# A change to a kernel

A Trainium2 kernel in raw Bass. Each change is traced through the code before it is run; then its result is given, and at the end why.

## The inputs

From the reference program:

~~~python
D_MODEL = 1024
BATCH = 1
SEQ = 512
DEPTH = 1
N_META = 16
HEAD_DIM = 64
SWA_Q_HEADS = D_MODEL // (2 * HEAD_DIM)
SWA_KV_HEADS = max(SWA_Q_HEADS // 4, 1)
SWA_GROUP = SWA_Q_HEADS // SWA_KV_HEADS
FOX_HEADS = D_MODEL // (2 * HEAD_DIM)
SWA_Q_W = SWA_Q_HEADS * HEAD_DIM
SWA_KV_W = SWA_KV_HEADS * HEAD_DIM
FOX_W = FOX_HEADS * HEAD_DIM
D_MIX = SWA_Q_W + FOX_W
OFF_QA = SWA_Q_W
OFF_KA = OFF_QA + SWA_KV_W
OFF_VA = OFF_KA + SWA_KV_W
OFF_QB = OFF_VA + FOX_W
OFF_KB = OFF_QB + FOX_W
OFF_VB = OFF_KB + FOX_W
D_PROJ = OFF_VB + FOX_HEADS
WINDOW = 128
BLOCK = 128
N_BUCKETS = 32
MAX_DISTANCE = 128
D_FF = -(-8 * D_MODEL // (3 * 256)) * 256
EPS = 1e-6
NEG_INF = -1e30
DEPTH_2 = 2
CONF_WIDTH = 512
CONF_KERNEL = 31
SC_WIDTH = 512
SC_KERNEL = 3
MLA_HEADS = 8
QK_NOPE = 64
QK_ROPE = 32
V_HEAD = 64
Q_LORA = 384
KV_LORA = 256
MLA_WIDTH = MLA_HEADS * V_HEAD
ROPE_THETA = 10000.0
Q_BLOCK = 128
N_BRANCH = 3
LN_EPS = 1e-5
RMS_EPS = 1e-6
ADA_SCALE = 0.5
def setup_inputs(seed=0):
    out = dict(first_inputs(seed))
    for name, value in second_inputs(seed + 1).items():
        if name != "x":
            out[name + "_2"] = value
    return out
def setup_inputs(seed=0):
    import zlib
    import numpy as np
    out = dict(_drawn_inputs(seed))
    spreads = {}
    factors = {'sinks': 8.0,
     'b_ada_2': 4.742,
     'conv_a_w_2': 3.335,
     'conv_a_b_2': 8.0,
     'ln_a_g_2': 8.0,
     'ln_a_b_2': 8.0,
     'w_a_out_2': 3.112,
     'q_norm_g_2': 8.0,
     'kv_norm_g_2': 8.0,
     'w_uq_2': 8.0,
     'w_ukv_2': 5.327,
     'w_c_out_2': 5.282}
    for name, (base, spread) in spreads.items():
        noise = np.random.default_rng([zlib.crc32(name.encode()), seed]).standard_normal(out[name].shape)
        drawn = base * np.exp(spread * noise) if base else spread * noise
        out[name] = __import__('jax').numpy.asarray(drawn.astype(out[name].dtype))
    for name, factor in factors.items():
        out[name] = (out[name] * factor).astype(out[name].dtype)
    return out
~~~

## The kernel

This version passes the check below. Parts that the changes do not touch are left out, as marked.

~~~python
import math
from contextlib import ExitStack
import numpy as np
import concourse.bass as bass
from concourse import mybir
ALU = mybir.AluOpType
ACT = mybir.ActivationFunctionType
AX = mybir.AxisListType
F32 = mybir.dt.float32
F32R = mybir.dt.float32r
I32 = mybir.dt.int32
P = 128
T = 512
NM = 16
D = 1024
KD = D // P
DH = 64
HEADS = 8
FF = 2816
KF = FF // P
NB = T // P
# ... lines 22 to 31 left out
SLOT = 2048
NBUF = 3
# ... lines 34 to 56 left out
    def add(self, k=1):
        self.n += k
    def val(self, extra=0):
        return self.base + (self.n + extra)
class Fills:
    def __init__(self, base0=0, base1=0):
        self.f = [Tally(base0), Tally(base1)]
    def take(self, b):
        self.f[b].add()
        return self.f[b].val()
class Chain:
    def __init__(self, eng, sem, base=0):
        self.eng, self.sem, self.base, self.n = eng, sem, base, 0
    def mark(self, ins):
        ins.then_inc(self.sem, 1)
        self.n += 1
        return self.n
    def need(self, mark):
# ... lines 75 to 81 stand in the diff
SQ1, SQ2 = 5 * KD, 5 + 2 * KC + EARLY + KD
SPREADS1 = 5
SQUARES2 = 5 + KC + KD + 2
NORM1, NORM2 = 5, 7
# ... lines 86 to 92 stand in the diff
Q2_TILES, QA_TILES, OF_TILES = 2, 4, 8
DENSE_STEPS = KD * (Q2_TILES + QA_TILES) + 4 * OF_TILES
FIRST_STEPS = 7
def dense_until(j):
    return FIRST_STEPS + -(-(j + 1) * (DENSE_STEPS - FIRST_STEPS) // BATCHES)
def dense_step(i):
    n1 = KD * (Q2_TILES + QA_TILES)
# ... lines 100 to 129 left out
def program(nc, a, out):
    ctx = ExitStack()
    with ctx:
# ... lines 133 to 143 left out
        def sem(name):
            return ctx.enter_context(nc.semaphore(name))
        h = sb("h", [P, KD, T])
        o_xh = at[0]
        Xh1 = sb("Xh1", [P, KD, NM + T], F32R)
        Xh = sb_at("Xh", [P, KD, T], F32R, o_xh)
        o_xl = at[0]
        Xl1 = sb("Xl1", [P, KD, NM + T], F32R)
        Xf1 = sb_at("Xf1", [P, KD, NM + T], F32, o_xl)
# ... lines 153 to 155 left out
        w_raw = sb("w_raw", [P, NBUF, SLOT])
        w_lo = sb_at("w_lo", [P, NBUF, SLOT], F32R, o_wlo)
        o_whi = at[0]
        w_hi = sb("w_hi", [P, NBUF, SLOT], F32R)
# ... lines 160 to 200 left out
        Vm = sb("Vm", [P, 640])
# ... lines 202 to 224 left out
        metaT = sb("metaT", [P, KD, NM])
# ... lines 226 to 234 left out
        act = sb("act", [P, KF, T], offset=R0)
# ... lines 236 to 240 left out
        sgate = sb_at("sgate", [P, 2, T], F32, R0 + KF * 4 * T + 4 * D)
        ada_prod = sb("ada_prod", [P, D], offset=R0 + KF * 4 * T)
# ... lines 243 to 280 left out
        moving = (o_xh, o_xl, o_yb, o_yc, o_cg, o_pc, o_ring, *o_fox, R0 + 4 * T * (KF + KD))
# ... lines 282 to 284 left out
        ps = ctx.enter_context(nc.psum_tensor("ps", [P, 8 * T], F32))
        def bank(b, n=T, p0=0, p1=P, c0=0):
            return ps[p0:p1, b * T + c0:b * T + c0 + n]
# ... lines 288 to 290 left out
        def sum_banks(L, c):
            return (3, 4) if c == 0 else (0, 1) if L + 1 < LAYERS else (2, 5)
        def spread_banks(L, c):
            return (B_O, B_ST) if c == 0 else (0, 1) if L + 1 < LAYERS else (3, 4)
        LAT_BANK = (2, 3, 4, 5, 0, 6)
        VC_BANK = (4, 5, 0, 1)
        consts_in = sem("consts_in")
# ... lines 298 to 303 stand in the diff
        w_landed = [sem(f"w_landed{i}") for i in range(NBUF)]
        w_hi_done = sem("w_hi_done")
        w_lo_done = sem("w_lo_done")
        tile_full = sem("tile_full")
        slot_done = sem("slot_done")
        bank_read = [sem("bank_read0"), sem("bank_read1")]
        sq_ready = sem("sq_ready")
# ... lines 311 to 343 left out
        v_read = sem("v_read")
# ... lines 345 to 350 left out
        brow_done = sem("brow_done")
# ... lines 352 to 400 left out
        def _(sp):
            for i in range(4):
                sp.dma_start(h[:, 2 * i:2 * i + 2, :], a["xT"][:, 2 * i:2 * i + 2, :]).then_inc(x_in[i], 16)
            def load(g):
                sp.dma_start(w_raw[:, g % NBUF, :], a["w"][g, :, :]).then_inc(w_landed[g % NBUF], 16)
            for g in range(N_SLOTS):
                if g >= NBUF:
                    sp.wait_ge(slot_done, g - NBUF + 1)
# ... lines 409 to 416 left out
        def _(pool):
            pool.dma_start(ident[:, :], a["ident"]).then_inc(first_in, 16)
            pool.dma_start(vec1[:, :], a["vec1"]).then_inc(first_in, 16)
            for i, pad in enumerate((Vm[:, :], PTm[:, :, :], Ka[0][DH:P, :], Ka[1][0:DH, :], Kb[DH:P, :, :])):
# ... lines 421 to 444 left out
            pool.wait_ge(brow_done, 1)
# ... lines 446 to 463 left out
            pool.wait_ge(slot_done, S_OW + 1)
# ... lines 465 to 497 left out
        def _(pe):
            def wait_fill(fills, b, lag=0):
# ... lines 500 to 502 left out
                fills.take(b)
            def mm3(o_, whi, wlo, xhi, xlo, start, stop):
                nc.tensor.matmul(o_, whi, xhi, start=start, stop=False)
                nc.tensor.matmul(o_, whi, xlo, start=False, stop=False)
                return nc.tensor.matmul(o_, wlo, xhi, start=False, stop=stop)
# ... lines 508 to 512 left out
            def w(g, c0, n=P):
                return w_hi[:, g % NBUF, c0:c0 + n], w_lo[:, g % NBUF, c0:c0 + n]
            def pair_tile(g, j, fills, xwait=None, xh=Xh[:, :, :], xl=Xl[:, :, :], lag=0):
                wait_fill(fills, j, lag)
                for k in range(KD):
# ... lines 518 to 520 left out
                    last = mm3(bank(j), whi, wlo, xh[:, k, :], xl[:, k, :], k == 0, k == KD - 1)
                return last
            def pair_slot(g, fills, xwait=None):
                split_ready(g)
                for j in range(2):
                    last = pair_tile(g, j, fills, xwait if j == 0 else None)
                    last.then_inc(tile_full if j == 0 else slot_done, 1)
# ... lines 528 to 560 left out
            def joined(k, half, cut=HALF):
                c = slice(cut, NM + T) if half else slice(0, cut)
                return Xh1[:, k, c], Xl1[:, k, c]
            def keys_tile(g, j):
                wait_fill(fills, j)
                for k in range(KD):
# ... lines 567 to 569 left out
                    for half in range(2):
                        last = mm3(bank(2 * j + half, HALF), whi, wlo, *joined(k, half), k == 0, k == KD - 1)
                last.then_inc(tile_full if j == 0 else slot_done, 1)
# ... lines 573 to 585 left out
            for b in range(2):
                fills.take(b)
            for k in range(KD):
                pe.wait_ge(lo_done, k + 1)
                split_ready(0, k // 2)
                for j in range(2):
                    whi, wlo = w(0, k * 2 * P + j * P)
                    for half in range(2):
                        n = HC if half else NM + HC
                        last = mm3(bank(2 * j + half, n), whi, wlo, *joined(k, half, NM + HC), k == 0, k == KD - 1)
                    if k == KD - 1:
                        last.then_inc(tile_full if j == 0 else slot_done, 1)
            pe.wait_ge(wf_split, 1)
            pe.wait_ge(meta_rt, 1)
            for half in range(2):
                for k in range(KD):
                    last = mm3(bank(B_O + half, HALF, 0, 8), wf_hi[:, k, :], wf_lo[:, k, :], *joined(k, half),
                               k == 0, k == KD - 1)
            last.then_inc(logits_full, 1)
            pe.wait_ge(va_copied, 1)
            for t in range(NB):
                nc.tensor.transpose(bank(4, P, c0=P * t), va[:, NM + t * P:NM + (t + 1) * P], ident[:, :])
            nc.tensor.transpose(bank(5, P, 0, NM), va[:, 0:NM], ident[:, :]).then_inc(va_turned, 1)
# ... lines 609 to 617 stand in the diff
                    if g == 3 and t % 2 == 0:
                        pe.wait_ge(bank_read[t // 2], fills.f[t // 2].val())
                    for kk in range(4):
                        k = 4 * (g - 3) + kk
                        whi, wlo = w(g, kk * T, T)
# ... lines 623 to 638 stand in the diff
                pair_tile(5, j, fills, None, Xh1[:, :, NM:NM + T], Xl1[:, :, NM:NM + T], 1 - j
                          ).then_inc(tile_full if j == 0 else slot_done, 1)
            def buffer(j, c0, n, p1=P):
                return ps[0:p1, 2 * T * (1 + j % 2) + c0:2 * T * (1 + j % 2) + c0 + n]
            def fox_scores(j):
                hd = batch_head(j)
# ... lines 645 to 671 left out
            def transposes(j):
# ... lines 673 to 678 left out
                for m_, (b, k) in enumerate(batch_turned(j)):
                    kk = k if j < FOX_BATCHES else k - max(b - 1, 0)
                    c = r0_of[b] + P * kk + (NM if j < FOX_BATCHES or kk else 0)
                    last = nc.tensor.transpose(buffer(j, 2 * P + P * m_, P), Pr[:, j % 2, c:c + P], ident[:, :])
                last.then_inc(t_full, 1)
            def values(j):
# ... lines 685 to 692 left out
                for e in range(2):
# ... lines 694 to 696 left out
                    both = head[:, first:second + 1:second - first, :]
                    heads.append((cols, head, both))
                for e, (cols, head, both) in enumerate(heads):
                    nc.tensor.matmul(both, Vm[:, cols], pair(PTm[:, e, :]), start=True, stop=False)
                m_ = 0
                while m_ < len(turned):
# ... lines 703 to 706 left out
                    for e, (cols, head, both) in enumerate(heads):
                        last = nc.tensor.matmul(both if n == 2 else head[:, b, :], V[:, k, cols],
# ... lines 709 to 714 left out
            def dense(until):
                nonlocal done
                for i in range(done, until):
# ... lines 718 to 721 left out
                    if g < S_OF:
                        whi, wlo = w(g, k * 2 * P + j * P)
                        xh, xl = Xh1[:, k, NM:NM + T], Xl1[:, k, NM:NM + T]
# ... lines 725 to 729 left out
                    last = mm3(bank(tile % 2), whi, wlo, xh, xl, k == 0, k == n - 1)
                    if k == n - 1:
                        last.then_inc(slot_done if j == (1 if g < S_OF else 3) else tile_full, 1)
                done = until
            def window_step(k, tiles):
                pe.wait_ge(o_lo, 4 + k + 1)
                for j in tiles:
# ... lines 737 to 739 left out
                    last = mm3(bank(j), whi, wlo, oh[4 + k], ol[4 + k], k == 0, k == 3)
                    if k == 3:
                        last.then_inc(slot_done if j == 3 else tile_full, 1)
# ... lines 743 to 770 left out
            for j in range(4):
                pe.wait_ge(bank_read[j % 2], fills.f[j % 2].val(-1))
                fills.take(j % 2)
                for k in range(4):
                    whi, wlo = w(S_OW + 1, k * T + j * P)
                    last = mm3(bank(j), whi, wlo, oh[4 + k], ol[4 + k], k == 0, k == 3)
                last.then_inc(slot_done if j == 3 else tile_full, 1)
            def two_slots(g, ready, b0, norm=None):
                split_ready(g)
                for k in range(KD):
# ... lines 781 to 783 left out
                    for i in range(4):
# ... lines 785 to 789 left out
                        last = mm3(bank(b0 + i), whi, wlo, Xh[:, k, :], Xl[:, k, :], k == 0, k == KD - 1)
                        if k == KD - 1:
                            last.then_inc(tile_full if i % 2 == 0 else slot_done, 1)
# ... lines 793 to 801 left out
            for g in range(S_GU + 2, S_DOWN):
                split_ready(g)
                for j in range(2):
                    pe.wait_ge(bank_read[j], fills.f[j].val(-1))
                    fills.take(j)
                    for k in range(KD):
                        whi, wlo = w(g, k * 2 * P + j * P)
                        last = mm3(bank(2 * ((g - S_GU) % 2) + j), whi, wlo, Xh[:, k, :], Xl[:, k, :],
                                   k == 0, k == KD - 1)
                    last.then_inc(tile_full if j == 0 else slot_done, 1)
# ... lines 812 to 818 left out
            def down_slot(q):
                g = S_DOWN + q
                split_ready(g)
                def product(kk, j):
                    r = 2 * (q % 2) + kk
                    whi, wlo = w(g, kk * D + j * P)
                    return mm3(bank(j), whi, wlo, act_h[:, r, :], act_l[:, r, :],
                               q == 0 and kk == 0, q == KF // 2 - 1 and kk == 1)
                if q < KF // 2 - 1:
                    for kk in range(2):
                        pe.wait_ge(al_done, 2 * q + kk + 1)
                        for j in (4, 5, 7, 0, 1, 2, 6, 3):
                            if q == 0 and kk == 0:
                                down_bank(j)
                            last = product(kk, j)
                    last.then_inc(slot_done, 1)
                else:
                    pe.wait_ge(al_done, 2 * q + 2)
                    for c in range(2):
                        cs = slice(HC * c, HC * (c + 1))
                        for j in range(KD):
# ... lines 840 to 845 left out
                            for kk in range(2):
                                r = 2 * (q % 2) + kk
                                whi, wlo = w(g, kk * D + j * P)
                                last = mm3(bank(j, HC), whi, wlo, act_h[:, r, cs], act_l[:, r, cs],
                                           c == 1 and kk == 0, kk == 1)
                            last.then_inc(slot_done if c == 1 and j == KD - 1 else tile_full, 1)
# ... lines 852 to 870 left out
            for q in range(KF // 2):
                down_slot(q)
            for b in range(2):
                fills.take(b)
# ... lines 875 to 914 left out
            for L in range(LAYERS):
# ... lines 916 to 920 left out
                for b in range(2):
                    fills.take(b)
# ... lines 923 to 925 left out
                for c in range(2):
                    cs = slice(HC * c, HC * (c + 1))
                    for k in range(KD):
# ... lines 929 to 942 left out
                        for i in range(4):
# ... lines 944 to 946 left out
                            last = mm3(bank(2 + i, HC, c0=HC * c), whi, wlo, Xh[:, k, cs], Xl[:, k, cs],
                                       k == 0, k == KD - 1)
                            if c == 1 and k == KD - 1:
                                last.then_inc(tile_full if i % 2 == 0 else slot_done, 1)
                split_ready(G + 2)
                for j in range(2):
                    fills.f[j].add(2)
                    for k in range(KD):
                        whi, wlo = w(G + 2, k * 2 * P + j * P)
                        last = mm3(bank(LAT_BANK[4 + j]), whi, wlo, Xh[:, k, :], Xl[:, k, :], k == 0, k == KD - 1)
                    last.then_inc(tile_full if j == 0 else slot_done, 1)
# ... lines 958 to 962 left out
                for s in range(2):
# ... lines 964 to 967 left out
                    for j in range(4):
                        wait_fill(fills, j % 2, 0 if s == 0 and j < 2 else 1)
                        for k in range(3):
                            whi, wlo = w(g, k * 4 * P + j * P)
                            last = mm3(bank(j), whi, wlo, lat_h[:, k, :], lat_l[:, k, :], k == 0, k == 2)
                        last.then_inc(slot_done if j == 3 else tile_full, 1)
# ... lines 974 to 976 left out
                for j in range(4):
                    wait_fill(fills, j % 2, 0 if j < 2 else 1)
                    for k in range(2):
                        whi, wlo = w(g, k * 4 * P + j * P)
                        last = mm3(bank(j), whi, wlo, lat_h[:, 3 + k, :], lat_l[:, 3 + k, :], k == 0, k == 1)
                    last.then_inc(tile_full, 1)
                for t in range(NB):
                    wait_fill(fills, t % 2, 1)
                    for k in range(2):
                        whi, wlo = w(g, D + k * T, T)
                        last = mm3(bank(VC_BANK[t]), lat_h[:, 3 + k, t * P:(t + 1) * P], lat_l[:, 3 + k, t * P:(t + 1) * P],
                                   whi, wlo, k == 0, k == 1)
                    last.then_inc(slot_done if t == NB - 1 else tile_full, 1)
# ... lines 990 to 993 left out
                def half_slot(i, j):
                    if j == 0:
                        split_ready(G + (L_A + i))
                    pair_tile(G + (L_A + i), j, fills).then_inc(tile_full if j == 0 else slot_done, 1)
                for hd in range(HEADS):
                    for b in range(NB):
# ... lines 1000 to 1004 left out
                        else:
                            if b == 1:
                                pe.wait_ge(qk_split, HEADS * L + (hd + 1))
                            last = mm3(bank(2 + b, P * (b + 1)), Qh[:, rows], Ql[:, rows], Kh[:, keys], Kl[:, keys],
# ... lines 1009 to 1033 left out
                def y_slot(s, yh, yl, ready, follows=False):
                    split_ready(G + s)
                    for j in range(4):
                        wait_fill(fills, j % 2, 1 if follows or j >= 2 else 0)
                        for k in range(KC):
# ... lines 1039 to 1041 left out
                            last = mm3(bank(j), whi, wlo, yh[:, k, :], yl[:, k, :], k == 0, k == KC - 1)
                        last.then_inc(slot_done if j == 3 else tile_full, 1)
# ... lines 1044 to 1055 left out
                for s in range(4):
# ... lines 1057 to 1060 left out
                    for j in range(2):
                        wait_fill(fills, j)
                        for k in range(KD):
# ... lines 1064 to 1068 left out
                            last = mm3(bank(j), whi, wlo, Xh[:, k, :], Xl[:, k, :], k == 0, k == KD - 1)
                        last.then_inc(tile_full if j == 0 else slot_done, 1)
                for c in range(2):
                    cs = slice(HC * c, HC * (c + 1))
                    for j in range(2):
                        wait_fill(fills, j)
                        for k in range(KD):
# ... lines 1076 to 1085 left out
                            last = mm3(bank(j, HC, c0=HC * c), whi, wlo, Xh[:, k, cs], Xl[:, k, cs], k == 0, k == KD - 1)
                        last.then_inc(slot_done if c == 1 and j == 1 else tile_full, 1)
# ... lines 1088 to 1094 left out
        def _(sc):
            def act_(o_, i_, f, **kw):
                return nc.scalar.activation(o_, i_, f, **kw)
            def slot_hi(g, part=None):
                if g >= N_SLOTS:
                    return
                sc.wait_ge(w_landed[g % NBUF], 16 * (g // NBUF + 1))
                if g >= NBUF:
                    sc.wait_ge(slot_done, g - NBUF + 1)
                c = slice(0, SLOT) if part is None else slice(part * SLOT // 4, (part + 1) * SLOT // 4)
                last = act_(w_hi[:, g % NBUF, c], w_raw[:, g % NBUF, c], ACT.Copy)
# ... lines 1106 to 1113 left out
            def hi(dst, n, k, src=None):
                sc.wait_ge(t_ready, n + 1)
                act_(dst, tmp[:, k % 2, :] if src is None else src, ACT.Copy).then_inc(hi_done, 1)
            def full(tf, g, last):
                if last:
                    sc.wait_ge(slot_done, g + 1)
                else:
                    tf.add()
                    sc.wait_ge(tile_full, tf.val())
            tf = Tally()
            sc.dma_start(metaT[:, :, :], a["metaT"]).then_inc(meta_in, 16)
# ... lines 1125 to 1128 left out
            def bias_rows():
                sc.wait_ge(brow_full, 1)
                act_(brow[:, 0, 0:ROW_W], bank(4, ROW_W), ACT.Copy)
                act_(brow[:, 0, ROW_W:ROW], bank(5, ROW_M), ACT.Copy).then_inc(brow_done, 1)
# ... lines 1133 to 1137 left out
            for j in range(KD):
                sc.wait_ge(x_in[j // 2], 16)
                square(h[:, j, :], j, j)
                if j == 1:
                    sc.wait_ge(meta_in, 32)
                    act_(sqm[:, :, :], metaT[:, :, :], ACT.Square, scale=D ** -0.5).then_inc(meta_sq, 1)
                    act_(wf_hi[:, :, :], wf[:, :, :], ACT.Copy).then_inc(wf_ready, 1)
# ... lines 1145 to 1151 left out
            for j in range(KD):
                hi(Xh1[:, j, :], j, j, Xf1[:, j, :])
            slot_hi(1)
            HALF = (NM + T) // 2
            full(tf, 0, False)
            sc.wait_ge(pads_zero, 5)
            for kv in range(2):
# ... lines 1159 to 1162 left out
                act_(blocks[:, :, P:P + NM], metas, ACT.Copy)
                act_(blocks[:, 0:2, 0:P], bank(0, HC, p0, p1, NM).rearrange("p (b n) -> p b n", n=P), ACT.Copy)
                act_(Ka[kv][r, 2 * (P + NM):3 * (P + NM) - NM], bank(1, P, p0, p1), ACT.Copy)
                last = act_(Ka[kv][r, 3 * (P + NM):KEYS], bank(1, P, p0, p1, P), ACT.Copy)
            last.then_inc(bank_read[0], 1)
            full(tf, 0, True)
            act_(va[:, 0:NM + HC], bank(2, NM + HC), ACT.Copy).then_inc(bank_read[1], 1)
            act_(va[:, NM + HC:NM + T], bank(3, HC), ACT.Copy).then_inc(va_copied, 1)
# ... lines 1171 to 1175 left out
            def keys_read(s, j):
                full(tf, s, j == 1)
                for e in range(2):
                    hd = 4 * (s - 1) + 2 * j + e
                    for half in range(2):
                        last = act_(Kb[0:DH, hd, HALF * half:HALF * (half + 1)],
                                    bank(2 * j + half, HALF, DH * e, DH * (e + 1)), ACT.Copy)
# ... lines 1183 to 1190 left out
            act_(cum[:, :], cum[:, :], ACT.Ln, bias=ones[0:8, 0:1]).then_inc(f_log, 1)
            keys_read(1, 1)
            slot_hi(3)
            keys_read(2, 0)
            keys_read(2, 1)
            slot_hi(4)
# ... lines 1197 to 1205 stand in the diff
                last.then_inc(bank_read[b], 1)
            slot_hi(6)
            sc.wait_ge(rows_out, 1)
            for j in range(2):
                full(tf, 5, j == 1)
                queries_read(2 * j, j)
# ... lines 1212 to 1227 left out
            def turned_copy(j):
# ... lines 1229 to 1233 left out
                act_(PT[:, j % 2, 0:n], ps[:, c + 2 * P:c + 2 * P + n], ACT.Copy)
                act_(PTm[0:NM, j % 2, :], ps[0:NM, c:c + 2 * P], ACT.Copy).then_inc(pt_done, 1)
            def out_hi(i):
                sc.wait_ge(pv_done, 2 * (i + 1))
                if i == 4:
                    sc.wait_ge(slot_done, S_OF)
                act_(oh[i], bank(B_O + i % 2), ACT.Copy).then_inc(o_hi, 1)
            def dense_read(t):
                last = t % 2 == 1 if t < Q2_TILES + QA_TILES else (t - Q2_TILES - QA_TILES) % 4 == 3
                g = S_Q2 + t // 2 if t < Q2_TILES + QA_TILES else S_OF + (t - Q2_TILES - QA_TILES) // 4
                full(tf, g, last)
                if t < Q2_TILES:
                    queries_read(4 + 2 * t, t % 2)
                elif t < Q2_TILES + QA_TILES:
                    act_(Qa[:, t - Q2_TILES, :], bank(t % 2), ACT.Copy, scale=-0.125).then_inc(bank_read[t % 2], 1)
                else:
                    act_(y1[:, t - Q2_TILES - QA_TILES, :], bank(t % 2), ACT.Copy).then_inc(bank_read[t % 2], 1)
# ... lines 1251 to 1268 left out
            for s in range(S_OW, S_GU):
                for j in range(4):
                    full(tf, s, j == 3)
                    n = 4 * (s - S_OW) + j
                    sc.wait_ge(bank_read[j % 2], FILL1[j % 2] - KF - 4 + n // 2)
# ... lines 1274 to 1287 left out
            act_(R[:, :], bank(B_O), ACT.Copy).then_inc(r_copied, 1)
            sc.wait_ge(c_in, 16)
            act_(cact[:, :], cact[:, :], ACT.Silu).then_inc(cact_done, 1)
            def down_hi(q):
                if q >= 2:
                    sc.wait_ge(slot_done, q + (S_DOWN - 1))
                for kk in range(2):
                    act_(act_h[:, 2 * (q % 2) + kk, :], act[:, 2 * q + kk, :], ACT.Copy).then_inc(ah_done, 1)
            f0, f1 = FILL1[0] - KF, FILL1[1] - KF
            for t in range(KF):
# ... lines 1298 to 1302 left out
                if t >= KF - 2:
                    down_hi(t - (KF - 2))
            tf.add(KF)
            sc.wait_ge(bank_read[1], FILL1[1] - 1)
            for q in range(1, KF // 2):
# ... lines 1308 to 1311 left out
            def down_square(j, c):
                cs = slice(HC * c, HC * (c + 1))
                if c == 0:
                    full(tf, SLOTS1 - 1, False)
# ... lines 1316 to 1325 left out
            def down_y(j):
                act_(y[:, j, :], bank(j), ACT.Copy).then_inc(even_y, 1)
# ... lines 1328 to 1364 left out
            assert tf.n == TF1, tf.n
            for L in range(LAYERS):
                G = SLOTS1 + SLOTS2 * L
                tf = Tally(TF1 + TF2 * L)
# ... lines 1369 to 1375 left out
                for k in range(5):
# ... lines 1377 to 1379 left out
                    full(tf, G + k // 2, k % 2 == 1)
                    square(bank(LAT_BANK[k]), nadd + k, k, 3 * P if k < 3 else 2 * P)
                    act_(lat[:, k, :], bank(LAT_BANK[k]), ACT.Copy).then_inc(bank_read[k % 2], 1)
                root(nsum)
                full(tf, G + L_CG, False)
# ... lines 1385 to 1389 left out
                act_(krope[96:P, 0, :], krope[64:96, 0, :], ACT.Copy).then_inc(kpe_both, 1)
                full(tf, G + L_CG, True)
# ... lines 1392 to 1395 left out
                for j in range(2):
                    full(tf, G + (L_CG + 1), j == 1)
# ... lines 1398 to 1403 left out
                def qk_round(hd):
# ... lines 1405 to 1409 left out
                    act_(Qh[:, :], Q[:, hd, :], ACT.Copy)
                    act_(Kh[:, :], K[:, hd, :], ACT.Copy).then_inc(qk_hi, 1)
                for j in range(4):
                    full(tf, G + L_UKV, False)
                    for e in range(2):
                        last = act_(K[0:DH, 2 * j + e, :], bank(j, T, DH * e, DH * (e + 1)), ACT.Copy,
# ... lines 1416 to 1419 left out
                def a_tile(i, j):
                    if j == 0:
                        full(tf, G + (L_A + i), False)
                        if i:
                            sc.wait_ge(bank_read[1], b1 + (13 + i))
                        act_(sig, bank(0), ACT.Sigmoid if i < 4 else ACT.Copy).then_inc(bank_read[0], 1)
                for t in range(NB):
                    full(tf, G + L_UKV, t == NB - 1)
                    act_(Vc[:, t, :], bank(VC_BANK[t]), ACT.Copy).then_inc(bank_read[t % 2], 1)
                    if t == 1:
                        next_hi(L_A + 1)
                for hd in range(HEADS):
# ... lines 1432 to 1441 left out
                    for b in range(NB):
# ... lines 1443 to 1445 left out
                        act_(PTc[hd % 2][:, P * tri(b):P * tri(b + 1)], bank(2 + b, P * (b + 1)), ACT.Copy
# ... lines 1447 to 1451 left out
                for s in range(4, 8):
                    next_hi(L_B + s + 1)
                    full(tf, G + (L_B + s), False)
# ... lines 1455 to 1459 left out
                for s in range(2):
                    next_hi(L_AG + s + 1)
                    for j in range(2):
                        full(tf, G + (L_AG + s), j == 1)
                        act_(ag[:, 2 * s + j, :], bank(j), ACT.Silu).then_inc(bank_read[j], 1)
                def scale_h(j):
                    if L == 0:
                        act_(h[:, j, :], h[:, j, :], ACT.Copy, scale=DEEPNORM_ALPHA).then_inc(h_scaled, 1)
# ... lines 1468 to 1470 left out
                def gate_tile(s, dst, q0, j):
                    full(tf, G + s, j == 1)
# ... lines 1473 to 1506 left out
                for s in range(2):
                    next_hi(L_M + 17 + s)
                    tf.add(3)
                    for j in range(4 * s, 4 * s + 4):
                        sc.wait_ge(t_ready, split0 + (KD + 17 + j + 1))
                        act_(Xh[:, j, :], m[:, j, :], ACT.Copy).then_inc(hi_done, 1)
# ... lines 1513 to 1571 left out
                assert tf.n == TF2, tf.n
        @block.vector
        def _(ve):
            own = Chain(ve, dve_own)
            def tt(o_, a_, b_, op):
                return nc.vector.tensor_tensor(o_, a_, b_, op)
# ... lines 1578 to 1582 left out
            def slot_lo(g, part=None):
# ... lines 1584 to 1587 left out
                last = tt(w_lo[:, g % NBUF, c], w_raw[:, g % NBUF, c], w_hi[:, g % NBUF, c], ALU.subtract)
# ... lines 1589 to 1606 left out
            def inv_root(norm):
                ve.wait_ge(rt_done, norm + 1)
                own.link(nc.vector.reciprocal(R[:, :], R[:, :]))
            def full(tf, g, last):
                if last:
                    ve.wait_ge(slot_done, g + 1)
                else:
                    tf.add()
                    ve.wait_ge(tile_full, tf.val())
# ... lines 1616 to 1630 left out
                else:
                    ve.wait_ge(sq_added, j)
                    tt(acc[:, :], acc[:, :], sq[:, j % 2, :], ALU.add).then_inc(sq_added, 1)
            ve.wait_ge(wf_ready, 1)
            tt(wf_lo[:, :, :], wf[:, :, :], wf_hi[:, :, :], ALU.subtract).then_inc(wf_split, 1)
            ve.wait_ge(first_in, 32)
            ve.wait_ge(meta_rt, 1)
# ... lines 1638 to 1643 stand in the diff
            ve.wait_ge(r_spread, 1)
            for j in range(KD):
                stt(Xf1[:, j, NM:NM + T], h[:, j, :], vec1[:, j:j + 1], bank(5), ALU.mult, ALU.mult).then_inc(t_ready, 1)
                if j:
                    rest(j - 1, 0, Xh1[:, j - 1, :], Xl1[:, j - 1, :], src=Xf1[:, j - 1, :])
                if 1 <= j < 3:
                    slot_lo(0, j + 1)
            rest(KD - 1, 0, Xh1[:, KD - 1, :], Xl1[:, KD - 1, :], src=Xf1[:, KD - 1, :])
            slot_lo(1)
            ve.wait_ge(tables_in, 16 * 3)
            own.link(ts(ntab[:, :], tab[:, :], -1.0, None, ALU.mult))
            nc.vector.tensor_copy(onehot_r[:, :], onehot[:, :])
            wide = ntab[:, :].rearrange("p (h i) -> p h i", i=1).to_broadcast([33, HEADS, REPS])
            own.link(nc.vector.tensor_copy(tabb_hi[:, :, :], wide))
# ... lines 1658 to 1661 left out
            nc.vector.tensor_copy(Vm[0:NM, 0:P], bank(5, P, 0, NM)).then_inc(v_read, 1)
            ve.wait_ge(consts_in, 16 * N_CONST)
            ts(nsink[:, :], sinkb[:, :], -1.0, None, ALU.mult).then_inc(nsink_done, 1)
            slot_lo(2)
            nc.vector.memset(Kb[64:66, :, :], 1.0)
            ve.wait_ge(f_log, 1)
            own.link(stt(fx[:, :], fx[:, :], 0.0, cum[:, :], ALU.min, ALU.subtract))
            every = ones[0:8, 0:1].to_broadcast([8, NM + T])
# ... lines 1670 to 1676 stand in the diff
            ve.wait_ge(pos_in, 16)
            own.link(nc.vector.tensor_copy(R[:, :], pos[:, :]))
            own.link(ts(ang, R[:, :], ropec[:, 0:1], None, ALU.mult))
            own.link(ts(cnt, ang, 1.0 / (2 * math.pi), ropec[:, 1:2], ALU.mult, ALU.add))
            own.link(ts(cnt, cnt, ROUND, None, ALU.add))
            own.link(ts(cnt, cnt, -ROUND, None, ALU.add))
            for part in (TWO_PI_1, TWO_PI_2, TWO_PI_3):
# ... lines 1684 to 1694 stand in the diff
            nc.vector.memset(rope_q[0:DH, :], 1.0).then_inc(ada_done, 1)
            slot_lo(6)
            slot_lo(7)
            def maxima(j):
                k0 = 2 * (j % 2)
                base = 2 * T * (1 + j % 2)
# ... lines 1701 to 1712 left out
            def normed(j):
                k0 = 2 * (j % 2)
                k = slice(k0, k0 + 2)
                if j >= FOX_BATCHES:
                    ve.wait_ge(exp_done, 2 * j + 2)
                    ve.wait_ge(sink_done, j - FOX_BATCHES + 1)
                    own.link(tt(rsum[:, k], rsum[:, k], esink[:, k], ALU.add))
                    own.link(nc.vector.reciprocal(rinv[:, k], rsum[:, k]))
                for i, (_, n, _, r0) in enumerate(batch_columns(j)):
                    c = slice(k0 + i, k0 + i + 1)
                    if j < FOX_BATCHES:
                        ve.wait_ge(exp_done, 2 * j + i + 1)
                        own.link(nc.vector.reciprocal(rinv[:, c], rsum[:, c]))
# ... lines 1726 to 1752 left out
            tf.n = TF1 - (2 * KD - 1) - KF - (S_GU - S_OW) * 3
            for s in range(S_OW, S_GU):
                for j in range(4):
                    full(tf, s, j == 3)
# ... lines 1757 to 1780 left out
            for j in range(KD):
                own.link(stt(tmp[:, j % 2, :], y1[:, j, :], vec1[:, KD + j:KD + j + 1], bank(5), ALU.mult, ALU.mult))
# ... lines 1783 to 1801 left out
            def down_lo(q):
                for kk in range(2):
                    ve.wait_ge(ah_done, 2 * q + kk + 1)
                    r = 2 * (q % 2) + kk
                    tt(act_l[:, r, :], act[:, 2 * q + kk, :], act_h[:, r, :], ALU.subtract).then_inc(al_done, 1)
            for t in range(KF):
                full(tf, S_GU + t, False)
# ... lines 1809 to 1813 left out
                own.link(tt(sgate[:, t % 2, :], sgate[:, t % 2, :], R[:, :], ALU.mult))
                if t >= KF - 2:
                    down_lo(t - (KF - 2))
                ve.wait_ge(slot_done, S_GU + t + 1)
# ... lines 1818 to 1822 left out
            for q in range(1, KF // 2):
# ... lines 1824 to 1826 left out
                if 2 <= q < 6:
                    c = 2 * KF + q - 2
                    ada_column(c, c // 2, c % 2, sgate[:, :, :].rearrange("p a n -> p (a n)"))
            ve.wait_ge(ada_copied, 24 * LAYERS)
            for l in range(LAYERS):
                own.link(tt(ada[:, 24 * l:24 * l + 24], ada[:, 24 * l:24 * l + 24], vec2[:, l, V_BADA:V_BADA + 24],
                            ALU.add))
                own.link(ts(ada[:, 24 * l + 8:24 * l + 16], ada[:, 24 * l + 8:24 * l + 16], 1.0, None, ALU.add))
# ... lines 1835 to 1838 left out
            own.link(tt(lnp[:, 1, :], ln_b, ada[:, 32:40], ALU.mult))
            own.link(tt(lnp[:, 1, :], lnp[:, 1, :], ada[:, 24:32], ALU.add))
# ... lines 1841 to 1856 left out
            def second_half(j):
                full(tf, SLOTS1 - 1, j == KD - 1)
# ... lines 1859 to 1866 left out
            def down_x(j, c):
# ... lines 1868 to 1872 left out
                own.link(stt(tmp[:, j % 2, cs], y[:, j, cs], vec1[:, 3 * KD + j:3 * KD + j + 1], bank(c, HC), ALU.mult, ALU.mult))
# ... lines 1874 to 1922 left out
            assert own.n == OWN1, ('own1', own.n)
            assert tf.n == TF1, tf.n
            for L in range(LAYERS):
                own = Chain(ve, dve_own, OWN1 + OWN2 * L)
                tf = Tally(TF1 + TF2 * L)
# ... lines 1928 to 1938 left out
                ve.wait_ge(slot_done, G + 3)
# ... lines 1940 to 1944 left out
                own.link(tt(krope[64:96, 0, :], krope[64:96, 0, :], krope[64:96, 1, :], ALU.add))
# ... lines 1946 to 1957 left out
                for s in range(2):
                    next_lo(L_UQ + s + 1)
                    for j in range(4):
                        full(tf, G + (L_UQ + s), j == 3)
                        tt(Q[:, 4 * s + j, :], bank(j), rope_q[:, :], ALU.mult).then_inc(bank_read[j % 2], 1)
                        bf.take(j % 2)
# ... lines 1964 to 1976 left out
                def norm2(hd, b):
                    p = Pc[:, P * tri(b):P * tri(b + 1)]
                    ve.wait_ge(exp2_done, U0 + (NB * hd + b + 1))
                    own.link(nc.vector.reciprocal(rinv[:, b:b + 1], rsum[:, b:b + 1]))
# ... lines 1981 to 1987 left out
                def conv_taps(n):
                    for t, k in taps[:n]:
# ... lines 1990 to 1992 left out
                        else:
                            own.need(tap_marks[t])
# ... lines 1995 to 1998 left out
                        else:
                            tap_marks[t] = own.mark(ins)
                    del taps[:n]
                for hd in range(HEADS):
# ... lines 2003 to 2010 left out
                    if hd < 4:
                        tf.add(1)
                        ve.wait_ge(slot_done, G + (L_A + hd + 1))
                        bf.take(1)
                        ve.wait_ge(bank_read[0], bf.take(0))
                        tt(ain[:, hd, TAPS - 1:TAPS - 1 + T], sig, bank(1), ALU.mult).then_inc(bank_read[1], 1)
                    else:
# ... lines 2018 to 2022 left out
                        bf.take(1)
                        ve.wait_ge(bank_read[0], bf.take(0))
                        ve.wait_ge(slot_done, G + (L_B + s + 1))
# ... lines 2026 to 2028 left out
                for s in range(4, 8):
                    next_lo(L_B + s + 1)
                    tf.add(1)
                    bf.take(1)
                    ve.wait_ge(bank_read[0], bf.take(0))
                    ve.wait_ge(slot_done, G + (L_B + s + 1))
# ... lines 2035 to 2038 left out
                    own.link(ts(c, bx[:, i, 0:T], vec(L, V_CBW + CB * i), None, ALU.mult))
                    for k in range(1, CB):
                        own.link(stt(c, bx[:, i, k:k + T], vec(L, V_CBW + CB * i + k), c, ALU.mult, ALU.add))
# ... lines 2042 to 2047 left out
                for s in range(2):
                    next_lo(L_AG + s + 1)
                    tf.add(1)
                    bf.take(0)
                    bf.take(1)
                    conv_taps(9)
                def merge_tiles(s, half, g_, br):
                    sums_at = []
                    for j in range(4):
                        full(tf, G + s, j == 3)
                        mj = m[:, 4 * half + j, :]
                        bf.take(j % 2)
                        if br == 1 and j >= 2:
                            own.need(sums_at[j - 2])
# ... lines 2062 to 2065 left out
                        else:
# ... lines 2067 to 2073 left out
                            else:
                                sums_at.append(own.mark(ins))
                def m_rest(j):
                    rest(split0 + (KD + 17 + j), 0, Xh[:, j, :], Xl[:, j, :], src=m[:, j, :])
                for br in range(2):
                    for half in range(2):
                        s = L_M + 6 * br + 3 * half
                        for e in range(2):
# ... lines 2082 to 2084 left out
                            bf.take(0)
                            bf.take(1)
# ... lines 2087 to 2089 left out
                for s in range(4):
# ... lines 2091 to 2093 left out
                    bf.take(0)
                    bf.take(1)
# ... lines 2096 to 2117 left out
                for s in range(4):
                    next_lo(L_WO + s + 1)
                    for j in range(2):
# ... lines 2121 to 2123 left out
                        if jj == EARLY:
# ... lines 2125 to 2129 left out
                            own.link(ins)
                            ve.sem_inc(rt_done, 1)
                        full(tf, G + (L_WO + s), j == 1)
# ... lines 2133 to 2135 left out
                        bf.take(j)
# ... lines 2137 to 2140 left out
                def half_tile(j, c):
                    cs = slice(HC * c, HC * (c + 1))
                    full(tf, G + (L_WO + 3), j == KD - 1 and c == 1)
# ... lines 2144 to 2146 left out
                    bf.take(j % 2)
# ... lines 2148 to 2390 left out
~~~

## The check

Each version is built for the chip and then run in the instruction-level simulator with its race detector on. The run must end, and the outputs must be finite and agree with the reference within bounds. A version can fail by a data race, a semaphore race, a deadlock, NaN or inf, wrong values, a read of memory that it has not written, or a refusal by the build. The simulator fills memory that was never written with NaN and refuses most reads of bytes that still belong to an earlier tile. The race detector takes semaphore waits and drains, with what follows from them, as order. Queue order serves between TensorE's matmuls and transposes, except in the row-tile case below; on another engine it does not order a compute instruction's write after an earlier compute instruction's read, whatever the distance. It also counts as data races, when nothing orders them, two engines on one PSUM bank and 32-partition quadrant, reads included; two matmuls from different row tiles of one tiling mode into one bank and quadrant; and two Pool instructions in which different Q7 cores both read or both write the same 16 partitions, the cores being counted from each operand's start partition. A wait on an engine's compute instruction covers its earlier compute instructions. Most reads of SBUF or PSUM bytes last written under another tensor's name are refused, padding included.

## Change 1, to the kernel above

~~~diff
--- before.py
+++ after.py
@@ -75,7 +75,7 @@
         self.eng.wait_ge(self.sem, self.base + mark)
     def link(self, ins):
         self.need(self.mark(ins))
-TF1, TF2 = 3 + NB + 1 + 3 + 6 + 6 + KF + 2 * KD - 1, 68
+TF1, TF2 = 3 + NB - 1 + 1 + 3 + 6 + 6 + KF + 2 * KD - 1, 68
 FILL1 = (5 + 3 + 4 + 4 + KF + 1, 4 + 3 + 4 + 4 + KF + 1)
 FILL2 = 56
 EARLY = KD // 2
@@ -86,7 +86,7 @@
 SP1, SP2 = 2 * KD, 5 + 3 * KC + KD
 HC = T // 2
 SUM_ORDER = (0, 1, 2, 5, 3, 4)
-OWN1, OWN2 = 130, 195
+OWN1, OWN2 = 133, 195
 BATCHES = 2 * HEADS * 2
 FOX_BATCHES = BATCHES // 2
 S_Q2, S_QA, S_OF, S_OW = 6, 7, 9, 11
@@ -298,6 +298,9 @@
         tables_in = sem("tables_in")
         first_in = sem("first_in")
         meta_in = sem("meta_in")
+        metas_ready = sem("metas_ready")
+        vm_part = sem("vm_part")
+        vm_copied = sem("vm_copied")
         logits_full = sem("logits_full")
         logits_read = sem("logits_read")
         x_in = [sem(f"x_in{i}") for i in range(4)]
@@ -609,9 +612,19 @@
             split_ready(1)
             keys_tile(1, 0)
             keys_tile(1, 1)
+            def meta_values(g):
+                pe.wait_ge(w_landed[g % NBUF], 16 * (g // NBUF + 1))
+                for kk in range(4):
+                    last = nc.tensor.matmul(bank(4, T, 32 * kk, 32 * kk + NM), metaT[:, 4 * (g - 3) + kk, :],
+                                            w_raw[:, g % NBUF, kk * T:(kk + 1) * T], start=g == 3, stop=g == 4)
+                last.then_inc(vm_part, 1)
             split_ready(2)
             keys_tile(2, 0)
+            pe.wait_ge(brow_done, 1)
+            pe.wait_ge(metas_ready, 1)
+            meta_values(3)
             keys_tile(2, 1)
+            meta_values(4)
             for g in (3, 4):
                 split_ready(g)
                 for t in range(NB):
@@ -623,16 +636,10 @@
                         c = slice(NM + t * P, NM + (t + 1) * P)
                         last = mm3(bank(t), Xh1[:, k, c], Xl1[:, k, c],
                                    whi, wlo, k == 0, k == KD - 1)
-                    if g == 4:
+                    if g == 4 and t < NB - 1:
                         last.then_inc(tile_full, 1)
-                if g == 3:
-                    pe.wait_ge(brow_done, 1)
-                    fills.take(0)
-                for kk in range(4):
-                    k = 4 * (g - 3) + kk
-                    whi, wlo = w(g, kk * T, T)
-                    last = mm3(bank(4, T, 0, NM), Xh1[:, k, 0:NM], Xl1[:, k, 0:NM], whi, wlo, k == 0, k == KD - 1)
                 last.then_inc(slot_done, 1)
+            fills.take(0)
             split_ready(5)
             for j in range(2):
                 pe.wait_ge(v_read, 2 + j)
@@ -1197,9 +1204,9 @@
             slot_hi(5)
             sc.wait_ge(ang_done, 1)
             act_(rope_q[:, :], sq[:, 0, :], ACT.Sin).then_inc(rope_done, 1)
-            tf.add(NB)
-            sc.wait_ge(slot_done, 5)
-            act_(Vm[0:NM, P:P + T], bank(4, T, 0, NM), ACT.Copy).then_inc(bank_read[0], 1)
+            tf.add(NB - 1)
+            sc.wait_ge(vm_part, 2)
+            act_(Vm[0:NM, P:P + T], bank(4, T, 0, NM), ACT.Copy).then_inc(vm_copied, 1)
             def queries_read(hd0, b):
                 for e in range(2):
                     last = act_(Qb[0:DH, hd0 + e, :], bank(b, T, DH * e, DH * (e + 1)), ACT.Copy, scale=-0.125)
@@ -1638,6 +1645,8 @@
             own.link(nc.vector.reciprocal(Rm[:, :], Rm[:, :]))
             for j in range(KD):
                 last = stt(Xf1[:, j, 0:NM], metaT[:, j, :], vec1[:, j:j + 1], Rm[:, :], ALU.mult, ALU.mult)
+            own.link(last)
+            nc.vector.tensor_copy(metaT[:, :, :], Xf1[:, :, 0:NM]).then_inc(metas_ready, 1)
             token_roots(0)
             for part in range(2):
                 slot_lo(0, part)
@@ -1670,7 +1679,9 @@
             nc.vector.tensor_tensor_scan(cum[:, :], every, fx[:, :], 0.0, ALU.mult, ALU.add).then_inc(cum_done, 1)
             ve.wait_ge(cum_done, 1)
             ts(ncum[:, :], cum[:, :], -1.0, None, ALU.mult).then_inc(cum_done, 1)
+            ve.wait_ge(vm_part, 1)
             slot_lo(3)
+            ve.wait_ge(vm_part, 2)
             slot_lo(4)
             slot_lo(5)
             ang, cnt = sq[:, 0, :], sq[:, 1, :]
@@ -1684,11 +1695,17 @@
                 own.link(stt(ang, cnt, -part, ang, ALU.mult, ALU.add))
             own.link(ts(ang, ang, ropec[:, 2:3], 3.1415925, ALU.add, ALU.min))
             ts(ang, ang, -3.1415925, None, ALU.max).then_inc(ang_done, 1)
+            ve.wait_ge(vm_copied, 1)
+            for c in range(1, 4):
+                both = tt(Vm[0:NM, P:P + T], bank(4, T, 32 * c, 32 * c + NM), Vm[0:NM, P:P + T], ALU.add)
+                if c < 3:
+                    own.link(both)
+            both.then_inc(bank_read[0], 1)
             ve.wait_ge(rows_zero, 1)
             nc.vector.memset(Qb[64:66, :, :], 1.0).then_inc(rows_out, 1)
+            tf.add(3)
             for t in range(NB):
-                tf.add()
-                ve.wait_ge(tile_full, 1 + 3 + t)
+                full(tf, 4, t == NB - 1)
                 nc.vector.tensor_copy(V[:, t, P:P + T], bank(t)).then_inc(v_read, 1)
             ve.wait_ge(rope_done, 1)
             own.link(ts(rope_q[:, :], rope_q[:, :], ropec[:, 3:4], None, ALU.mult))
~~~

### Trace

1. The hunks in order.
- TF1 falls by 1; OWN1 rises by 3.
- Semaphores `metas_ready`, `vm_part` and `vm_copied` are added.
- PE: `meta_values(3)` and `meta_values(4)` are added, one after each tile of slot 2. They write bank 4 at partitions 0, 32, 64, 96 (16 rows each) from `metaT` and `w_raw`. The old mm3 into bank 4 goes, the `brow_done` wait and `fills.take(0)` move, and tile t=3 of slot 4 loses its `tile_full`.
- ScalarE: the Vm copy waits for `vm_part` 2 and raises `vm_copied`.
- VectorE: normalised meta columns go into `metaT`; waits on `vm_part` precede `slot_lo(3)` and `slot_lo(4)`; three adds sum the quadrants into Vm; the V loop uses `full`.

2. TF1 and `tile_full`. Slots 0, 1 and 2 raise it once each: 3. Slot 4 raises it for t=0..2: 4, 5, 6. Slot 5, j=0: 7. ScalarE counts 3, then `tf.add(NB - 1)` gives 6, then `full(tf, 5, False)` waits for 7. The constant loses exactly one, in agreement.

3. VectorE's tally: `tf.add(3)`, then `full` waits for 4, 5, 6, and for t=3 `slot_done` 5. The old loop waited for `1 + 3 + t`, also 4, 5, 6. This needs `tf.n` to be 0 beforehand; its setting is left out. Afterwards `tf.n = TF1 - ...` replaces it. With t=3, `last.then_inc(slot_done, 1)` is the fifth increment, for the bank 3 matmul.

4. OWN1: `own.link(last)` is one, and `own.link(both)` for c=1, 2 is two. 130 + 3 = 133.

5. Is `metaT` written while still read? ScalarE's Square reads it, and VectorE waits for `meta_rt` before these lines. The stt instructions read it as well; `own.link(last)` waits for the last, which covers the earlier ones. The same link makes `Xf1[:, :, 0:NM]` visible to the copy.

6. The copy reads `Xf1`, whose bytes later become `Xl1`. VectorE queue order would not order that write after the read. The copy precedes the stt carrying `t_ready`; `hi` waits for `t_ready` and raises `hi_done`. The body of `rest` is left out, but it subtracts the `Xh1` that `hi` wrote, so it must stand behind `hi_done`; that chain covers the copy.

7. Are the `w_raw` bytes still raw when PE reads them? `slot_lo` writes `w_lo`, placed at `o_wlo`, whose definition is left out; the new waits suit an overlay on `w_raw`. For g=3 (index 0) PE waits for `w_landed[0]` 32, and `slot_lo(3)` waits for `vm_part` 1. For g=4 (index 1) PE waits for `w_landed[1]` 32, and `slot_lo(4)` waits for `vm_part` 2. Either way the bytes are read under the name the DMA wrote. Load 6 into index 0 needs `slot_done` 4, raised by a PE matmul after `meta_values`; load 7 needs 5. `slot_hi` only reads `w_raw`.

8. Does the earlier `brow_done` wait stop PE for ever? The bias matmuls are not printed. ScalarE must call `bias_rows` before the Vm copy, since the old PE stood at `brow_done` before `slot_done` 5. The printed lines from Ln to that copy hold no call, so it precedes Ln and `keys_read(1, 1)`. `keys_tile(2, 1)` begins by waiting for that read, so PE must issue the bias matmuls before that tile, at latest in `keys_tile(2, 0)`. The moved wait comes after it. No cycle there.

9. VectorE stops at `vm_part` 1 before `slot_lo(3)`. PE needs `slot_lo(2)`, issued earlier, `keys_read(1, 0)`, `brow_done` and `metas_ready`. For `vm_part` 2, `keys_tile(2, 1)` needs `keys_read(1, 1)`, behind Ln. VectorE's own `f_log` wait also lies before this point. Loads 3 and 4 need `slot_done` 1 and 2, already raised by slots 0 and 1. Then `slot_lo(5)`, `ang_done`, the Sin, `vm_copied` and the adds follow one way.

10. Accumulation in bank 4. Each kk has its own quadrant; g=3 uses start=True, g=4 start=False. The Trainium skill's PSUM page states that `first_mm` clears the bank only on the quadrants written, so four groups do not clear one another. Between them `keys_tile(2, 1)` writes banks 2 and 3 only. All four matmuls contract 128 rows, so they differ in column tile, not row tile. Output starts 0, 32, 64, 96 are legal column positions, and 512 fp32 columns fill one bank. Both operands are plain F32.

11. Values: chunk kk and slot g use k = 4(g−3)+kk against columns kk·T, as the removed code did. Quadrant c holds k = c and c+4. The copy takes c=0, the adds c=1..3: the whole contraction.

12. The adds: inputs are PSUM at 32c and SBUF at 0, output SBUF at 0. The Trainium skill's VectorE page restricts two SBUF inputs in different quadrants; here only one is in SBUF, and only one in PSUM. The add onto itself has identical patterns. `vm_copied` orders the first, `own.link` the second and third.

13. Bank 4 conflicts: the copy waits for `vm_part` 2, raised by the last matmul. VectorE's reads wait for `vm_copied`. Earlier scalar reads are behind `brow_done`. Later Fox buffers and Vm's readers come after PE's `v_read` 2 before slot 5; that V copy follows the adds, so it covers them and, through `vm_copied`, the scalar copy.

14. Can `bank_read[0]` be met by the wrong engine now that VectorE raises it? `keys_read(2, 0)` precedes `vm_copied` on ScalarE. The next scalar increment, in `queries_read(0, 0)`, follows the `rows_out` wait, and `rows_out` is on a VectorE memset after the last add. The order is total, and the number of increments is unchanged. Moving `fills.take(0)` past g=4 changes no wait, because the fill waits in that loop stand under g == 3.

15. Weighing: no printed line leads to a fault. The riskiest access is PE reading `w_raw`, closed by `ve.wait_ge(vm_part, 1)` and `ve.wait_ge(vm_part, 2)`; the increment on `bank_read[0]` is closed by `rows_out`. What remains open is the starting value of VectorE's `tf` and the unprinted bias and waiting lines. The forecast is a pass.

Verdict before the run: it passes the check (chance of passing: 77 in 100).

### Result

The version passed the check. It also gave the right result on a Trainium2 chip.

## Why change 1 passed

A near version failed with a data race:

~~~text
PsumBankConflict: PSUM bank conflict (core 0): DVE READ(ps) and the earlier PE WRITE(ps) both use PSUM bank 0, partitions 0-31, and nothing orders them: the earlier instruction is PE instruction #454 and engine DVE is only synchronized with PE instructions through #394.
Prior Instruction I-1269 :  PE Matmult out=[dt.float32@ps_set:[[4096, 128], [1, 512]]] in=[dt.float32r@w_hi_58_set+3584:[[6144, 128], [1, 512]], dt.float32r@Xl1_52_set+3712:[[4224, 128], [1, 128]]] start_tensor_calc=False stop_tensor_calc=True tile_size=(128, 128) tile_position=(0, 0)  update:S[tile_full]++1
[cut]
~~~

From that version to this one:

~~~diff
--- before.py
+++ after.py
@@ -1704,4 +1704,5 @@
             ve.wait_ge(rows_zero, 1)
             nc.vector.memset(Qb[64:66, :, :], 1.0).then_inc(rows_out, 1)
+            tf.add(3)
             for t in range(NB):
                 full(tf, 4, t == NB - 1)
~~~

The place that broke in the near version is the loop copying V out of banks 0 to 3. The old wait was absolute: `ve.wait_ge(tile_full, 1 + 3 + t)`. Now `full(tf, 4, t == NB - 1)` waits for VectorE's own tally, and only for the first three tiles; the last waits for `slot_done` 5, because `if g == 4 and t < NB - 1:` takes `tile_full` off it.

PE raises `tile_full` once in each of slots 0, 1 and 2, so slot 4's tiles bring it to 4, 5 and 6. `tf.add(3)` moves the tally past the first three increments. The tally's starting value is in left-out lines, most likely 0; the waits are then 4, 5, 6.

The near version differs only by lacking that line. Its waits would be 1, 2, 3, met by the earlier slots. The message fits: the PE write is to bank 0 with `w_hi` offset 3584 = 2048 + 3·512 (slot 4, kk 3) and `Xl1` offset 3712 = 7·528 + 16 (k 7, t 0). It is the closing matmul of tile t=0, carrying `tile_full`. The DVE read is the V copy of bank 0: the wait for `slot_done` 5 at t=3 would cover that write, and between the `vm_part` waits and it the printed VectorE lines read bank 0 only there. The message's rule, also on the PSUM page, is that two engines may not touch one bank and quadrant unordered.

The trace in hindsight. The forecast was right. Step 3 decided it: it counted 4, 5, 6 after `tf.add(3)` and matched them to PE's increments in step 2, which recount correctly. Step 3 left the starting tally open. The near run settles that it is small enough for the first wait to be met early without the line; 0 remains the likely value. Step 8 rested on the unprinted bias matmuls and the unprinted body of `wait_fill`, step 6 on the body of `rest`, and step 7 on the placement of `w_lo`; the pass shows no race or deadlock there in the simulator.

To carry over. When a wait on a literal semaphore value is replaced by one from a running tally, recount the producer's earlier increments and check that the consumer's tally has been advanced past those it never waited for.
